# A change to a kernel

A Trainium2 kernel in Tile. Each change is traced through the code before it is run; then its result is given, and at the end why.

## The inputs

From the reference program:

~~~python
D_MODEL = 1024
BATCH = 1
SEQ = 256
DEPTH = 1
HEAD_DIM = 64
HEADS_DIFF = 4
HEADS_MOBA = 8
N_HEADS_TOTAL = HEADS_DIFF + HEADS_MOBA
DIFF_WIDTH = HEADS_DIFF * 2 * HEAD_DIM
MOBA_WIDTH = HEADS_MOBA * HEAD_DIM
MIX_WIDTH = DIFF_WIDTH + MOBA_WIDTH
IN_PROJ_WIDTH = 3 * MIX_WIDTH
DIFF_Q_BLOCK = 128
MOBA_BLOCK = 256
MOBA_TOPK = 3
MOBA_Q_CHUNK = 16
NUM_BUCKETS = 32
MAX_DISTANCE = 2048
N_GROUPS = 4
EXPERTS_PER_GROUP = 8
N_EXPERTS = N_GROUPS * EXPERTS_PER_GROUP
EXPERTS_PER_TOKEN = 2
EXPERT_HIDDEN = 256
DISPATCH_CHUNK = 256
RMS_EPS = 1e-6
NEG_INF = -1e30
DEPTH_2 = 2
N_A = DEPTH_2 // 2
N_B = DEPTH_2 - N_A
EXPAND = 2
D_INNER = EXPAND * D_MODEL
SSM_HEAD_DIM = 64
SSM_HEADS = D_INNER // SSM_HEAD_DIM
HEADS_PER_GROUP = SSM_HEADS // N_GROUPS
D_STATE = 128
CONV_K = 4
CONV_DIM = D_INNER + 2 * N_GROUPS * D_STATE
IN_PROJ_DIM = 2 * D_INNER + 2 * N_GROUPS * D_STATE + SSM_HEADS
CHUNK = 128
DT_MIN = 0.001
DT_MAX = 0.1
SB_HEAD_DIM = 64
SB_BLOCK = 128
def setup_inputs(seed=0):
    out = dict(first_inputs(seed))
    for name, value in second_inputs(seed + 1).items():
        if name != "x":
            out[name + "_2"] = value
    return out
def setup_inputs(seed=0):
    import zlib
    import numpy as np
    out = dict(_drawn_inputs(seed))
    spreads = {}
    factors = {'lambda_q1': 8.0,
     'moba_q_g': 3.306,
     'moba_k_g': 3.092,
     'm_conv_b_2': 6.623,
     'm_D_2': 2.779,
     'kv_norm_2': 4.254,
     'k_norm_2': 8.0,
     's_norm_2': 4.474,
     'q_norm_2': 8.0,
     'ple_norm_2': 6.426}
    for name, (base, spread) in spreads.items():
        noise = np.random.default_rng([zlib.crc32(name.encode()), seed]).standard_normal(out[name].shape)
        drawn = base * np.exp(spread * noise) if base else spread * noise
        out[name] = __import__('jax').numpy.asarray(drawn.astype(out[name].dtype))
    for name, factor in factors.items():
        out[name] = (out[name] * factor).astype(out[name].dtype)
    return out
~~~

## The kernel

This version passes the check below. Parts that the changes do not touch are left out, as marked.

~~~python
import math
from contextlib import ExitStack
from itertools import islice
import concourse.bass as bass
import concourse.tile as tile
from concourse import mybir
from concourse._compat import with_exitstack
F = mybir.dt.float32
R = mybir.dt.float32r
BF = mybir.dt.bfloat16
I32 = mybir.dt.int32
AF = mybir.ActivationFunctionType
OP = mybir.AluOpType
AX = mybir.AxisListType
PSUM = bass.MemoryType.PSUM
DRAM = bass.MemoryType.DRAM
ENG = mybir.EngineType
P = 128
SEQ = 256
D = 1024
EPS = 1e-6
NEG = -1e30
NE = 32
CAP = 32
SM = {}
# ... lines 26 to 31 left out
SMW = _at
CS = {}
# ... lines 34 to 38 left out
CSW = _at
W386 = 386
NKEEP = 4
NMORE = 5
NREST = 1
NHALF = 3
NHALF_C = 4
LAG = 2
CUT = 42
TURNS = (10, 12)
DELAY = 3
WARM = 8
START = (4,0,3)
POOL_HALVES = (86, 92, 94, 96, 98, 100) + tuple(range(9, 56, 4))
TAIL = (8, 3, 3, 2, 1, 3, 2, 3, 2, 6)
MOE_END = 16 + 96 + 2
def merge(*parts):
    live = [[g, n, 0] for g, n in parts]
    while live:
        live.sort(key=lambda a: a[2] / a[1])
        a = live[0]
        a[2] += 1
        try:
            next(a[0])
        except StopIteration:
            live.remove(a)
def run(*gens):
    for g in gens:
        for _ in g:
            pass
def seq(*gens):
    for g in gens:
        yield from g
class Ring:
    def __init__(self, nc, specs, last):
        self.nc, self.specs, self.last = nc, specs, last
        self.pools, self.free = {}, {}
        self.tiles, self.where, self.issued, self.used, self.ended = {}, {}, 0, 0, 0
    def add(self, name, pool, slots, bufs=None, once=False):
        self.pools[name] = (pool, bufs or slots, once)
        self.free[name] = self.free.get(name, 0) + slots
        self.fill()
    def fill(self):
        while self.issued < len(self.specs):
            i = self.issued
            names = [n for n in self.pools if self.free[n] and (n == "w" or i < self.last)]
            if not names:
                return
            name = names[0]
            pool, bufs, _ = self.pools[name]
            t = pool.tile([P, 2048], F, name=f"w{i}", tag=name, bufs=bufs)
# ... lines 90 to 94 left out
    def take(self):
        t = self.tiles.pop(self.used)
        self.used += 1
        return t
    def issue(self):
        name = self.where[self.ended]
        if not self.pools[name][2]:
            self.free[name] += 1
        self.ended += 1
        self.fill()
class Halves:
    def __init__(self, tiles):
        self.tiles = tiles
    def __getitem__(self, key):
        k = key[1]
        if isinstance(k, slice):
            return self.tiles[k.start // 4][key[0], :, key[2], key[3]]
        return self.tiles[k // 4][key[0], k % 4, key[2], key[3]]
class Dense:
    def __init__(self, nc, ring, pool, bufs, plan):
        self.nc, self.ring, self.pool, self.bufs, self.plan, self.n = nc, ring, pool, bufs, plan, 0
        self.ready, self.left, self.cur, self.half, self.behind, self.after = [], 0, None, 0, None, None
        self.pieces, self.extra = None, None
    def allow(self, units):
        self.left += 2 * units
    def refill(self):
# ... lines 121 to 125 left out
        w = self.cur[:, self.half * 1024:(self.half + 1) * 1024]
        if self.extra is not None and self.n % (self.bufs + 1) == self.bufs:
            wh, wl = self.extra[:, 0], self.extra[:, 1]
        else:
            wh = self.pool.tile([P, 2, 512], R, name="wh", tag="wh", bufs=self.bufs)
            wl = self.pool.tile([P, 2, 512], R, name="wl", tag="wl", bufs=self.bufs)
# ... lines 132 to 140 left out
        if self.pieces:
            for j, early in enumerate(self.pieces):
                i = nc.vector.tensor_tensor(wl[:, j, :], w[:, 512 * j:512 * j + 512], wh[:, j, :].bitcast(F), op=OP.subtract)
                self.after(i, early)
# ... lines 145 to 149 left out
        else:
            nc.gpsimd.tensor_tensor(wl.rearrange("p a b -> p (a b)"), w, whf.bitcast(F), op=OP.subtract)
        self.ready.append((wh, wl))
        self.left -= 1
        self.half += 1
# ... lines 155 to 157 left out
    def pop(self):
        if not self.ready:
            self.refill()
        return self.ready.pop(0)
@with_exitstack
def tile_network(ctx, tc, A, out, dbg=None):
    nc = tc.nc
    dbg = dbg or {}
    pers = ctx.enter_context(tc.tile_pool(name="pers", bufs=1))
    ringp = ctx.enter_context(tc.tile_pool(name="ringp", bufs=1, reuse_waits="tile"))
    small = ctx.enter_context(tc.tile_pool(name="small", bufs=4))
    phM = ExitStack()
    ringx = phM.enter_context(tc.tile_pool(name="ringx", bufs=1, reuse_waits="tile"))
    psum = ctx.enter_context(tc.tile_pool(name="psum", bufs=1, space=PSUM))
    phP = ExitStack()
    banks = [phP.enter_context(tc.tile_pool(name="banksA", bufs=1, space=PSUM, reuse_waits="tile"))]
    nosync = mybir.DependencyInfo(mybir.DependencyClass.NoSync, mybir.DependencyReason.DATA)
    latest = {}
    def mm(o, lhsT, rhs, **kw):
        i = nc.tensor.matmul(o, lhsT, rhs, **kw)
        key = o.tensor.name
        if key in latest:
            tc.add_manual_dep(i.ins, latest[key], nosync, reason="order within a bank")
        latest[key] = i.ins.name
        return i
    def after(late, early):
        tc.add_manual_dep(late.ins, early.ins.name, nosync, reason="order")
    def ps(tag, bufs, pool=psum):
        return pool.tile([P, 512], F, name=tag, tag=tag, bufs=bufs)
    def ps_dn():
        return ps("dn", 3, banks[0])
    def ps_at():
        return ps("at", 2, banks[0])
    def ps_tp():
        return ps("tp", 2)
    def ps_pv():
        return ps("pv", 1)
    def pool(stack, name, side="left"):
        return stack.enter_context(tc.tile_pool(name=name, bufs=1, side=side, reuse_waits="tile"))
    def dump(name, ap):
        if name in dbg:
            nc.sync.dma_start(dbg[name], ap)
# ... lines 200 to 205 left out
    x = pers.tile([P, 2, D], F, name="x")
    cst = pers.tile([P, CSW], F, name="cst")
    sm = pers.tile([P, SMW], F, name="sm")
    idg = pers.tile([P, 184], F, name="idg")
    ident, gcs = idg[:, 0:P], idg[:, P:184]
    def C(n):
        return cst[:, CS[n][0]:CS[n][1]]
    def S(n, j=0, w=1):
        return sm[:, SM[n][0] + j:SM[n][0] + j + w]
# ... lines 215 to 223 left out
    first = ringx.tile([P, 2, D], F, name="first", tag="wt", bufs=2)
    u1 = Halves([ringx.tile([P, 4, 2, SEQ], R, name=f"u1{i}", tag="wu", bufs=2) for i in range(2)])
# ... lines 226 to 231 left out
    oh = work.tile([33, 384], F, name="oh", tag="wt", bufs=2)
    nc.sync.dma_start(oh, A["oh"])
    lamv = work.tile([P, 4, 64], F, name="lamv", tag="e", bufs=3)
    nc.sync.dma_start(lamv.rearrange("p a b -> p (a b)"),
                      bass.AP(tensor=A["lam"].tensor, offset=A["lam"].offset, ap=[[0, P], [1, 256]]))
    nc.sync.dma_start(cst, A["cst"])
    ring.add("w", ringp, NKEEP - 3, NKEEP)
    ring.add("wx", ringx, NMORE)
    mhalf = pers.tile([P, 1], F, name="mhalf")
    nc.vector.memset(mhalf, -0.5)
    def keep_warm(n, behind, bank=None):
        pz = bank or ps_tp()
        for _ in range(n):
            i = nc.tensor.matmul(pz[0:1, 0:SEQ], mhalf, mhalf.to_broadcast([P, SEQ]), start=True, stop=True)
            if behind:
                tc.add_manual_dep(i.ins, behind, nosync, reason="order")
            behind = i.ins.name
        return i
    def rsqrt(ss, n, inv):
        v = small.tile([P, n], F, name="rs_v", tag=f"rs_v{n}")
        nc.vector.tensor_scalar(v, ss, inv, EPS, op0=OP.mult, op1=OP.add)
        r = small.tile([P, n], F, name="rs_r", tag=f"rs_r{n}", bufs=6 if n == 1 else 4)
        nc.gpsimd.tensor_tensor(r, v, mhalf.to_broadcast([P, n]), op=OP.pow)
        return r
    def row_scale(tok, junk, behind):
        ss = small.tile([P, 1], F, name="ss", tag="ss")
        after(nc.scalar.activation(junk, x[:, tok, :], AF.Square, accum_out=ss), behind)
        return rsqrt(ss, 1, 1.0 / D)
    waiting = {}
    def feed(t, c, outs, src=None):
        if t == 0:
            waiting[c] = [ps_tp(), ps_tp()]
        pts = waiting[c]
        if src is None:
            src = x[:, t, 512 * c:512 * c + 512]
        for b in range(4):
            i = nc.tensor.transpose(pts[b // 2][:, b % 2 * SEQ + t * P:b % 2 * SEQ + t * P + P],
                                    src[:, b * P:(b + 1) * P], ident)
        latest["turned"] = i.ins.name
        if t == 0:
            return None
        for j, dst in outs:
            for b in range(4):
                k = 4 * c + b
                p2 = pts[b // 2][:, b % 2 * SEQ:b % 2 * SEQ + SEQ]
                hi = dst[:, k, 0, :]
                i = nc.scalar.activation(hi, p2, AF.Copy, scale=gain_of(j, k))
                i2 = nc.vector.scalar_tensor_tensor(dst[:, k, 1, :], p2, gain_of(j, k), hi.bitcast(F), op0=OP.mult,
                                                    op1=OP.subtract)
        return i, i2
    def gain_of(j, k):
        return gcs[:, 8 * j + k:8 * j + k + 1]
    def new_sums():
        return small.tile([P, 4], F, name="s4", tag="s4", bufs=2)
    def squares(t, c, junk, sums, scale=1.0 / 32):
        cs = slice(512 * c, 512 * c + 512)
        nc.scalar.activation(junk, x[:, t, cs], AF.Square, scale=scale, accum_out=sums[:, 2 * t + c:2 * t + c + 1])
    def scale_of(t, r, sums, eps=EPS):
        v_ = small.tile([P, 1], F, name="v_", tag="v_")
        i = nc.vector.tensor_scalar(v_, sums[:, 2 * t + 1:2 * t + 2], sums[:, 2 * t:2 * t + 1], eps, op0=OP.add,
                                    op1=OP.add)
        nc.gpsimd.tensor_tensor(r, v_, mhalf, op=OP.pow)
        return i
    later, latest_sums = [], []
    def tick():
        for a in later:
            a[0] -= 1
        for a in [a for a in later if a[0] <= 0]:
            later.remove(a)
            a[1]()
    def nat(dense, xT, groups, evac, bank=ps_dn, by_token=False):
        for group in groups:
            acc = [bank(), bank()]
            for ui, (c, kb) in enumerate(group):
                halves_ = []
                order = ((0, 0), (1, 0), (0, 1), (1, 1)) if by_token else ((0, 0), (0, 1), (1, 0), (1, 1))
                for at, (hf, tok) in enumerate(order):
                    if len(halves_) <= hf:
                        halves_.append(dense.pop())
                    wh, wl = halves_[hf]
                    ends = ui == len(group) - 1 and hf == 1
                    for k in range(2):
                        kk = kb + 2 * hf + k
                        xh = xT[:, kk, 0, tok * P:(tok + 1) * P]
                        xl = xT[:, kk, 1, tok * P:(tok + 1) * P]
                        mm(acc[tok], xh, wh[:, k, :], start=ui + hf + k == 0, stop=False)
                        mm(acc[tok], xh, wl[:, k, :], start=False, stop=False)
                        mm(acc[tok], xl, wh[:, k, :], start=False, stop=ends and k == 1)
                        yield
                    if ends:
                        evac(tok, c, acc[tok])
                    if at % 2:
                        tick()
                        if not by_token:
                            dense.refill()
                        elif at == 3:
                            dense.refill()
                            dense.refill()
    def trans(dense, xT, evac):
        acc = [ps_dn(), ps_dn()]
        for h4 in range(4):
            wh, wl = dense.pop()
            for fp in range(2):
                for k in range(2):
                    kk = 2 * h4 + k
                    for f in range(2):
                        fs = slice((2 * fp + f) * P, (2 * fp + f + 1) * P)
                        o = acc[fp][:, f * SEQ:(f + 1) * SEQ]
                        mm(o, wh[:, k, fs], xT[:, kk, 0, :], start=kk == 0 and f == 0, stop=False, skip_group_check=True)
                        mm(o, wh[:, k, fs], xT[:, kk, 1, :], start=False, stop=False, skip_group_check=True)
                        mm(o, wl[:, k, fs], xT[:, kk, 0, :], start=False, stop=kk == 7, skip_group_check=True)
                    yield
                if h4 == 3:
                    evac(fp, acc[fp].rearrange("p (f t) -> p f t", f=2))
            tick()
            dense.refill()
    def add_into_x(tok, c, acc):
        xs_ = x[:, tok, c * 512:(c + 1) * 512]
        return nc.vector.tensor_tensor(xs_, xs_, acc, op=OP.add)
    def head_norm(p, acc, rtok, gain, dst, tok, kb, back=False):
        sq = p.tile([P, 512], F, name="sq", tag="sq", bufs=2) if p else sqs_[tok]
        nc.scalar.activation(sq, acc, AF.Square, scale=rtok)
        s8 = small.tile([P, 8], F, name="s8", tag="s8")
        sums8 = nc.vector.tensor_reduce(s8, sq.rearrange("p (h d) -> p h d", h=8), axis=AX.X, op=OP.add)
        r = rsqrt(s8, 8, 1.0 / 64)
        def scaled():
            i = nc.vector.scalar_tensor_tensor(sq.rearrange("p (h d) -> p h d", h=8),
                                               acc.rearrange("p (h d) -> p h d", h=8), rtok,
                                               r[:, :, None].to_broadcast([P, 8, 64]), op0=OP.mult, op1=OP.mult)
            after(i, latest_sums[0])
        latest_sums[:] = [sums8]
        later.append([1, scaled])
        def turned():
            pt = ps_tp()
            for b in range(4):
                nc.tensor.transpose(pt[:, b * P:(b + 1) * P], sq[:, b * P:(b + 1) * P], ident)
            p4 = pt.rearrange("p (b t) -> p b t", b=4)
            nc.scalar.activation(dst[:, kb:kb + 4, tok * P:(tok + 1) * P], p4[:, :, ::-1] if back else p4, AF.Copy,
                                 scale=gain)
        later.append([DELAY, turned])
    dense = Dense(nc, ring, whl, NHALF - 1, ())
    dense.extra = ringx.tile([P, 2, 2, 512], R, name="whl", tag="wn", bufs=1)
    dense.allow(16)
    keep_warm(START[0], None, ps_pv())
    dense.refill()
    for c in range(2):
        for t in range(2):
            last = feed(t, c, [(0, u1)])
            if c == 0 and START[1 + t]:
                keep_warm(START[1 + t], latest["turned"], ps_pv())
        dense.refill()
    r1 = [row_scale(t, first[:, 0, :], last[0]) for t in range(2)]
    ring.add("wt", ringx, 2)
    gcol = pers.tile([P, 4], F, name="gcol")
    qT = {}
    qk = ringx.tile([P, 2, 4, SEQ], F, name="qk", tag="wq", bufs=1)
    qT["qd"], qT["kd"] = qk[:, 0], qk[:, 1]
    for n in ("qm", "km"):
        qT[n] = work.tile([P, 4, SEQ], F, name=n)
    vb = ringx.tile([P, 2, 1024], F, name="vb", tag="wv", bufs=1)
    vd = vb[:, 0, :].rearrange("p (t n) -> p t n", t=2)
    bias = [vb[:, 1, :].rearrange("p (h s) -> p h s", h=4)]
    wb = ringx.tile([P, 2048], F, name="wb", tag="ws", bufs=1)
    sqs_ = [wb[:, 512 * i:512 * i + 512] for i in range(2)]
    bias += [wb[:, 1024:2048].rearrange("p (h s) -> p h s", h=4), work.tile([P, 4, SEQ], F, name="bias2")]
    vm = work.tile([P, 2, 512], F, name="vm")
    yT = Halves([q.tile([P, 4, 2, SEQ], R, name=f"yT{i}", tag=f"pp{1 - i}") for i, q in enumerate((ppool, pp0))])
    def proj(names):
        for n in names:
            bank = ps_at if n == "qd" else ps_dn
            if n[0] == "v":
                dst = vd if n == "vd" else vm
                yield from nat(dense, u1, [[(0, 0), (0, 4)]],
                               lambda tok, c, acc: nc.scalar.activation(dst[:, tok, :], acc, AF.Copy, scale=r1[tok]),
                               bank, n == "vm")
            else:
                g = {"qd": gcol[:, 0:1], "kd": S("kg_d"), "qm": gcol[:, 1:2], "km": S("kg_m")}[n]
                yield from nat(dense, u1, [[(0, 0), (0, 4)]],
                               lambda tok, c, acc: head_norm(None, acc, r1[tok], g, qT[n], tok, 0, n[0] == "q"), bank,
                               n == "qm")
    exps, pairs = [], []
    def products(q, k, blk, both):
        pas = [ps_at() for _ in both]
        for cols, qs, ks in ((slice(0, P), slice(0, P), slice(0, P)), (slice(P, 384), slice(P, SEQ), slice(0, SEQ))):
            for pa, i in zip(pas, both):
                rows = slice(64 * i, 64 * i + 64)
                mm(pa[:, cols], q[rows, blk, qs], k[rows, blk, ks], start=True, stop=True)
        return pas
    def softmax(pa, b):
        e = work.tile([P, 384], F, name="e", tag="e", bufs=3)
        mx = small.tile([P, 2], F, name="mx", tag="mx")
        nc.vector.tensor_tensor_reduce(e[:, 0:P], pa[:, 0:P], b[:, P:SEQ], 1.0, -3e38, OP.add, OP.max, mx[:, 0:1])
        nc.vector.tensor_tensor_reduce(e[:, P:384], pa[:, P:384], b, 1.0, -3e38, OP.add, OP.max, mx[:, 1:2])
        nc.vector.tensor_scalar(mx, mx, -1.0, None, op0=OP.mult)
        sums = small.tile([P, 2], F, name="sums", tag="sums")
        exps.append(nc.scalar.activation(e[:, 0:P], e[:, 0:P], AF.Exp, bias=mx[:, 0:1], accum_out=sums[:, 0:1]))
        nc.scalar.activation(e[:, P:384], e[:, P:384], AF.Exp, bias=mx[:, 1:2], accum_out=sums[:, 1:2])
        ri = small.tile([P, 2], F, name="ri", tag="ri")
        nc.vector.reciprocal(ri, sums)
        return e, ri
    def scale_q(dst, src, r):
        nc.vector.tensor_scalar(dst[:, 0:P], src[:, 0:P], r[:, 0:1], None, op0=OP.mult)
        nc.vector.tensor_scalar(dst[:, P:384], src[:, P:384], r[:, 1:2], None, op0=OP.mult)
    def transposed(w):
        pt = ps_tp()
        for b in range(3):
            nc.tensor.transpose(pt[:, b * P:(b + 1) * P], w[:, b * P:(b + 1) * P], ident)
        wt = work.tile([P, 384], F, name="wt", tag="wt", bufs=2)
        nc.scalar.activation(wt, pt[:, 0:384], AF.Copy)
        return wt
    W = {}
    def diff_first(h):
        pas = products(qT["qd"], qT["kd"], h, (0, 1))
        e0, r0 = softmax(pas[0], bias[0][:, h, :])
        yield
        e1, r1_ = softmax(pas[1], bias[0][:, h, :])
        nl = small.tile([P, 2], F, name="nl", tag="nl")
        nc.vector.tensor_scalar(nl, r1_, nlam, None, op0=OP.mult)
        scale_q(e0, e0, r0)
        nc.vector.scalar_tensor_tensor(e0[:, 0:P], e1[:, 0:P], nl[:, 0:1], e0[:, 0:P], op0=OP.mult, op1=OP.add)
        nc.vector.scalar_tensor_tensor(e0[:, P:384], e1[:, P:384], nl[:, 1:2], e0[:, P:384], op0=OP.mult, op1=OP.add)
        W[h] = e0
    def forward(b, acc):
        two = [yT[:, b, i, slice(0, SEQ)].rearrange("p (t s) -> p t s", t=2) for i in range(2)]
        return two[0], two[1], acc[:, 0:SEQ].rearrange("p (t s) -> p t s", t=2)[:, :, ::-1]
    def diff_second(h):
        wt = transposed(W.pop(h))
        yield
        pv = ps_pv()
        vh = vd[:, :, h * P:(h + 1) * P]
        mm(pv[:, 0:P], wt[:, 0:P], vh[:, 0, :], start=True, stop=True)
        mm(pv[:, P:SEQ], wt[:, P:SEQ], vh[:, 0, :], start=True, stop=False)
        mm(pv[:, P:SEQ], wt[:, SEQ:384], vh[:, 1, :], start=False, stop=True)
        s2 = small.tile([P, 2], F, name="s2", tag="s2")
        o = work.tile([P, SEQ], F, name="o", tag="o", bufs=1)
        nc.scalar.activation(o[:, 0:P], pv[:, 0:P], AF.Square, accum_out=s2[:, 0:1])
        nc.scalar.activation(o[:, P:SEQ], pv[:, P:SEQ], AF.Square, accum_out=s2[:, 1:2])
        r = rsqrt(s2, 2, 1.0 / 128)
        yield
        nc.vector.tensor_tensor(o.rearrange("p (t d) -> p t d", t=2), pv[:, 0:SEQ].rearrange("p (t d) -> p t d", t=2),
                                r[:, :, None].to_broadcast([P, 2, P]), op=OP.mult)
        yield
        yield
        pt = ps_tp()
        for t in range(2):
            nc.tensor.transpose(pt[:, t * P:(t + 1) * P], o[:, t * P:(t + 1) * P], ident)
        yh, yl, yin = forward(h, pt)
        nc.scalar.activation(yh, yin, AF.Copy, scale=gcol[:, 3:4])
        nc.vector.scalar_tensor_tensor(yl, yin, gcol[:, 3:4], yh.bitcast(F), op0=OP.mult, op1=OP.subtract)
    def diff_all():
        for h in range(5):
            if h < 4:
                yield from diff_first(h)
                yield
            if h > 0:
                yield from diff_second(h - 1)
                yield
    def moba_first(h):
        if h % 2 == 0:
            pairs[:] = products(qT["qm"], qT["km"], h // 2, (0, 1))
        e, r = softmax(pairs[h % 2], bias[1 + h // 4][:, h % 4, :])
        scale_q(e, e, r)
        W[h] = e
        yield
    def pv_pair(pv, wt, i, v):
        rows = slice(64 * i, 64 * i + 64)
        nc.tensor.matmul(pv[rows, 0:SEQ], v[:, 0, :], wt[:, 0:SEQ], start=True, stop=False, skip_group_check=True)
        nc.tensor.matmul(pv[rows, P:SEQ], v[:, 1, :], wt[:, SEQ:384], start=False, stop=True, skip_group_check=True)
    def moba_all():
        pv = None
        for h in range(9):
            if h < 8:
                yield from moba_first(h)
                if h == 3:
                    ring.add("ws", ringx, 1)
            if h > 0:
                j = h - 1
                wt = transposed(W.pop(j))
                yield
                if j % 2 == 0:
                    pv = ps_pv()
                pv_pair(pv, wt, j % 2, vm[:, :, j * 64:(j + 1) * 64])
                if j % 2:
                    b = 4 + j // 2
                    yh, yl, yin = forward(b, pv)
                    nc.scalar.activation(yh, yin, AF.Copy)
                    nc.vector.tensor_tensor(yl, yin, yh.bitcast(F), op=OP.subtract)
                yield
    run(proj(["kd"]))
    dramp = phA.enter_context(tc.tile_pool(name="dramA", bufs=1, space=DRAM))
    pl = ps_at()
    mm(pl[0:12, 0:384], sm[0:33, SM["rb"][0]:SM["rb"][1]], oh, start=True, stop=True)
    lrow = work.tile([12, 384], F, name="lrow", tag="wt", bufs=2)
    nc.scalar.activation(lrow, pl[0:12, 0:384], AF.Copy)
    ldram = dramp.tile([12, 384], F, name="ldram")
    nc.gpsimd.dma_start(ldram, lrow)
    def load_bias(i):
        nc.sync.dma_start(bias[i], bass.AP(tensor=ldram.tensor, offset=ldram.offset + i * 4 * 384,
                                           ap=[[1, P], [384, 4], [1, SEQ]]))
    for i in range(3):
        load_bias(i)
    lp = work.tile([P, 2, 64], F, name="lp", tag="o", bufs=1)
    nc.vector.tensor_tensor(lp, lamv[:, 0:4:2, :], lamv[:, 1:4:2, :], op=OP.mult)
    ls2 = small.tile([P, 2], F, name="ls2", tag="ls2")
    nc.vector.tensor_reduce(ls2, lp, axis=AX.X, op=OP.add)
    le2 = small.tile([P, 2], F, name="le2", tag="le2")
    nc.scalar.activation(le2, ls2, AF.Exp)
    nlam = pers.tile([P, 1], F, name="nlam")
    lam_init = 0.8 - 0.6 * math.exp(-0.3 * 0)
    nc.vector.scalar_tensor_tensor(nlam, le2[:, 1:2], -lam_init, le2[:, 0:1], op0=OP.add, op1=OP.subtract)
    nc.vector.tensor_scalar(gcol[:, 0:1], S("qg_d"), 0.125, None, op0=OP.mult)
    nc.vector.tensor_scalar(gcol[:, 1:2], S("qg_m"), 0.125, None, op0=OP.mult)
    nc.vector.tensor_scalar(gcol[:, 2:3], S("qg_s"), 0.125, None, op0=OP.mult)
    nc.vector.tensor_scalar(gcol[:, 3:4], S("sub"), 1.0 - lam_init, None, op0=OP.mult)
    run(proj(["qd", "vd"]))
    merge((proj(["km", "qm", "vm"]), 48), (diff_all(), 32))
    dense.extra = None
    ring.add("wn", ringx, 1)
    ring.add("wq", ringx, 1)
    ring.add("wv", ringx, 1)
    ring.add("wu", ringx, 2)
    merge((nat(dense, yT, [[(0, 0)], [(1, 0)]], add_into_x), 16), (moba_all(), 24))
    ring.add("pp1", ppool, 1, once=True)
    phA.close()
    phB = ExitStack()
    ra = pool(phB, "workR")
    ring.add("xo", ra, 1, once=True)
    xTr = ra.tile([P, 8, SEQ], F, name="xTr", tag="xt", bufs=1)
    rt = sm[:, SM["rt"][0]:SM["rt"][1]].rearrange("p (k n) -> p k n", k=8)
    for k in range(8):
        nc.vector.tensor_scalar(rt[:, k, :], rt[:, k, :], gain_of(5, k), None, op0=OP.mult)
    pr = ps_pv()
    lg = pr[:, 0:72].rearrange("p (t n) -> p t n", t=2)
    r2 = [ra.tile([P, 1], F, name=f"r2{t}") for t in range(2)]
    sums = new_sums()
    cnt_b = ra.tile([P, 2 * P], BF, name="cnt_b", tag="dw", bufs=1)
    nc.scalar.activation(cnt_b, cst[:, CS["le"][0]:CS["one"][1]], AF.Copy)
    def add_and_square(t, c, acc):
        add_into_x(t, c, acc)
        squares(t, c, ra.tile([P, 512], F, name="junk", tag="oe", bufs=1), sums)
    def turn(t, c):
        if t == 0:
            waiting[c] = [ps_tp(), ps_tp()]
        for b in range(4):
            nc.tensor.transpose(waiting[c][b // 2][:, b % 2 * SEQ + t * P:b % 2 * SEQ + t * P + P],
                                x[:, t, (4 * c + b) * P:(4 * c + b + 1) * P], ident)
        if t == 0:
            return
        for b2 in range(2):
            k = 4 * c + 2 * b2
            p2 = waiting[c][b2].rearrange("p (b t) -> p b t", b=2)
            if b2:
                nc.vector.tensor_copy(xTr[:, k:k + 2, :], p2)
            else:
                nc.scalar.activation(xTr[:, k:k + 2, :], p2, AF.Copy)
    def logits(t, c):
        for k in range(4 * c, 4 * c + 4):
            mm(lg[:, t, :], xTr[:, k, t * P:(t + 1) * P], rt[:, k, :], start=k + t == 0, stop=k == 7,
               skip_group_check=True)
    for i, _ in enumerate(nat(dense, yT, [[(0, 4)], [(1, 4)]], add_and_square)):
        if i in TURNS:
            turn(TURNS.index(i), 0)
    turn(0, 1)
    logits(0, 0)
    turn(1, 1)
    logits(1, 0)
    logits(0, 1)
    logits(1, 1)
    dump("x1", x)
    for t in range(2):
        scale_of(t, r2[t], sums)
    phR.close()
    phP.close()
    phP = ExitStack()
    banks[0] = phP.enter_context(tc.tile_pool(name="banksB", bufs=1, space=PSUM, reuse_waits="tile"))
    sums_of = [[ps(f"acc{t}{c}", 1, banks[0]) for c in range(2)] for t in range(2)]
    def ps_gx():
        return ps("gx", 1, banks[0])
    mw = pool(phB, "workB")
    ring.add("pp0", pp0, 1, once=True)
    ring.add("xr", mw, NREST)
    ring.add("xt", ra, 1, once=True)
    keep_warm(WARM, latest[pr.tensor.name])
    gl, el = lg[:, :, 0:4], lg[:, :, 4:36].rearrange("p t (g e) -> p t g e", g=4)
    ones_f = C("one")
    def rt_tile(shape, name):
        return ra.tile([P] + shape, F, name=name, tag=name)
# ... lines 619 to 634 left out
    def new_disp():
        return ra.tile([P, 2, 4, CAP], F, name="disp", tag="disp", bufs=1)
# ... lines 637 to 639 left out
    before = C("before").rearrange("p (e f) -> p e f", e=8)
# ... lines 641 to 649 left out
    asg = ra.tile([P, 2, 32], BF, name="asg")
# ... lines 651 to 658 left out
    def dispatch(g):
        for t in range(2):
            i = nc.vector.tensor_tensor(disp[g][:, t], C("i1")[:, None, :].to_broadcast([P, 4, CAP]),
                                        pos[:, t, 4 * g:4 * g + 4, None].to_broadcast([P, 4, CAP]), op=OP.is_equal)
        return i
# ... lines 664 to 669 left out
    over = ra.tile([P, 1], I32, name="over")
    nc.vector.tensor_scalar(over, cmax, float(CAP), None, op0=OP.is_gt)
    oh1, oh2 = rt_tile([2, 8], "oh1"), rt_tile([2, 8], "oh2")
    after(nc.vector.tensor_scalar(oh1, rank, 0.0, None, op0=OP.is_equal), d0)
    after(nc.vector.tensor_scalar(oh2, rank, 1.0, None, op0=OP.is_equal), d0)
    wo1, wo2 = rt_tile([2, 8], "wo1"), rt_tile([2, 8], "wo2")
    m1, m2 = rt_tile([2], "m1"), rt_tile([2], "m2")
    after(nc.vector.tensor_reduce(m1, e8, axis=AX.X, op=OP.max), d0)
# ... lines 678 to 685 left out
    for t in range(2):
        exps.append(nc.scalar.activation(dm[:, t:t + 1], dm[:, t:t + 1], AF.Exp, scale=r2[t]))
    w1 = rt_tile([2], "w1")
    nc.vector.scalar_tensor_tensor(w1, dm, 1.0, sg, op0=OP.add, op1=OP.mult)
# ... lines 690 to 699 left out
    def overflow():
        flag = nc.values_load(over[0:1, 0:1], min_val=0, max_val=1)
        with tc.If(flag > 0):
            xTr = ra.tile([P, 8, SEQ], F, name="oxTr", tag="xt", bufs=1)
            for t in range(2):
                xn = mw.tile([P, D], F, name="oxn", tag="xg", bufs=1)
# ... lines 706 to 712 left out
            with tc.For_i(0, 8, 1) as gv:
                for e4 in range(4):
                    wdn = ra.tile([P, 2, 2, 512], F, name="owdn", tag="xo", bufs=1)
# ... lines 716 to 719 left out
                    for k2 in range(4):
                        wgu = mw.tile([P, 2, 512], F, name="owgu", tag="xg", bufs=1)
                        nc.gpsimd.dma_start(wgu, A["wgu"][bass.ds(gv, 1), 2 * k2:2 * k2 + 2, :, e4 * 512:(e4 + 1) * 512]
                                          .rearrange("o k p n -> p (o k) n"))
                        for t in range(2):
                            for k in range(2):
                                mm(pgs[t], xTr[:, 2 * k2 + k, t * P:(t + 1) * P], wgu[:, k, :],
                                   start=k2 + k == 0, stop=k2 == 3 and k == 1)
                    wc = rt_tile([2, 32], "wc")
                    w2c = rt_tile([2], "w2c")
# ... lines 730 to 733 left out
                    for t in range(2):
                        pg_ = pgs[t]
                        sl = mw.tile([P, 256], F, name="osl", tag="sl", bufs=1)
# ... lines 737 to 741 left out
                        hT = mw.tile([P, 2, P], F, name="ohT", tag="hT", bufs=1)
                        nc.scalar.activation(hT, pt[:, 0:SEQ].rearrange("p (k t) -> p k t", k=2), AF.Copy)
                        for c in range(2):
# ... lines 745 to 747 left out
                            oe = ra.tile([P, 512], F, name="ooe", tag="oe", bufs=1)
                            nc.scalar.activation(oe, po, AF.Copy, scale=w2c[:, t:t + 1])
                            mm(sums_of[t][c], ident, oe, start=False, stop=False, skip_group_check=True)
    def combine_T(g):
        dw = ra.tile([P, 2, 4, CAP], F, name="dw", tag="dw", bufs=1)
        nc.vector.tensor_tensor(dw, disp[g],
                                we[:, :, 4 * g:4 * g + 4, None].to_broadcast([P, 2, 4, CAP]), op=OP.mult)
        pt = ps_tp()
        for t in range(2):
            nc.tensor.transpose(pt[:, t * P:(t + 1) * P], dw[:, t].rearrange("p e c -> p (e c)"), ident)
        cmb = mw.tile([P, 2, P], F, name="cmb", tag="cmb", bufs=1)
        nc.vector.tensor_scalar(cmb.rearrange("p t s -> p (t s)"), pt[:, 0:SEQ], 0.0, None, op0=OP.is_gt)
        sw = small.tile([P, 1], F, name="sw", tag="sw")
        nc.vector.tensor_reduce(sw, pt[:, 0:SEQ], axis=AX.X, op=OP.add)
        return cmb, sw
    def gather(g, j, xg):
        cut = 2 if g == 0 else 4
        pgs = [ps_gx()]
        if g == 0:
            pgs.append(ps_tp())
        for b in range(4):
            pg_ = pgs[b // cut]
# ... lines 770 to 780 left out
    def slot_scale(g):
        pt = ps_tp()
        for t in range(2):
            mm(pt[:, 0:1], disp[g][:, t].rearrange("p e c -> p (e c)"), r2[t], start=t == 0, stop=t == 1)
        rs = small.tile([P, 1], F, name="rs", tag="rs")
        nc.vector.tensor_copy(rs, pt[:, 0:1])
        return rs
    def new_xg():
        return mw.tile([P, 8, P], F, name="xg", tag="xg", bufs=1)
    pp, pT = [], []
    def load_pT(i):
        pT.append(mw.tile([P, 2, SEQ], F, name="pT", tag="pT", bufs=1))
        nc.gpsimd.dma_start(pT[i], A["pT"][:, i])
    def ple_proj(i):
        pp.append((pp0, ppool)[i].tile([P, 2, D], F, name=f"pp{i}", tag=f"pp{i}"))
        w = ring.take().rearrange("p (k n) -> p k n", k=2)
        for t in range(2):
            for c in range(2):
                pp_ = ps_gx()
                for k in range(2):
                    mm(pp_, pT[i][:, k, t * P:(t + 1) * P], w[:, k, c * 512:(c + 1) * 512], start=k == 0, stop=k == 1)
                nc.scalar.activation(pp[i][:, t, c * 512:(c + 1) * 512], pp_, AF.Copy, scale=0.5)
        ring.issue()
# ... lines 804 to 806 left out
    def in_turn(i):
        if "experts" in latest:
            after(i, latest["experts"])
        latest["experts"] = i
        return i
    def warm(g, j):
        if g == 7 and TAIL[j]:
            latest["experts"] = keep_warm(TAIL[j], latest["experts"].ins.name, ps_gx())
    def next_xg(g):
        if g == 7:
            return xg
        disp.append(new_disp())
        dispatch(g + 1)
        t = new_xg()
        for j in range(2):
            gather(g + 1, j, t)
        return t
# ... lines 824 to 826 left out
    for g in range(8):
        pgu = ps_pv()
        for k in range(8):
            if g == 0 and k == 2:
                gather(0, 1, xg)
            w = ring.take()
# ... lines 833 to 840 left out
        sl = mw.tile([P, 256], F, name="sl", tag="sl", bufs=1)
# ... lines 842 to 850 left out
        hT = mw.tile([P, 2, P], F, name="hT", tag="hT", bufs=1)
        nc.vector.tensor_copy(hT, pt[:, 0:SEQ].rearrange("p (k t) -> p k t", k=2))
        for c in range(2):
# ... lines 854 to 862 left out
            oe = ra.tile([P, 512], F, name="oe", tag="oe", bufs=1)
            nc.scalar.activation(oe, po, AF.Copy, scale=sw)
            for t in range(2):
# ... lines 866 to 868 left out
                if g == 7:
                    added = add_into_x(t, c, sums_of[t][c])
                    squares(t, c, xg[:, 0:4, :].rearrange("p a b -> p (a b)"), sums)
            if c:
                warm(g, 9)
            if g != 1 and c == 0:
                xg = next_xg(g)
        if g == 1:
# ... lines 877 to 891 left out
    banks[0] = phP.enter_context(tc.tile_pool(name="banksC", bufs=1, space=PSUM, reuse_waits="tile"))
    dump("x2", x)
    whl = pool(ctx, "whlC")
    dense = Dense(nc, ring, whl, NHALF_C, POOL_HALVES)
    dense.after = after
    dense.allow(len(specs) - ring.used)
    phC, phT = ExitStack(), ExitStack()
    uw = pool(ctx, "halves")
    cw = pool(phC, "workC")
    tw = pool(phT, "tmpC", "right")
    def halves(name):
        return Halves([uw.tile([P, 4, 2, SEQ], R, name=f"{name}{i}", tag=f"u{i}", bufs=1) for i in range(2)])
    u = halves("uC")
    rC = [small.tile([P, 1], F, name="rC", tag="rC") for _ in range(2)]
    for t in range(2):
        summed = scale_of(t, rC[t], sums)
    dense.pieces = [added, summed]
    dense.refill()
    for c in range(2):
        xn = [tw.tile([P, 512], F, name="xn", tag="xn", bufs=4) for _ in range(2)]
# ... lines 912 to 916 left out
    for _ in range(NHALF_C - 3):
        dense.refill()
    dense.behind = None
    def time_steps():
        wdh = tw.tile([P, 8, 32], R, name="wdh")
        wdl = tw.tile([P, 8, 32], R, name="wdl")
# ... lines 923 to 930 left out
        dta, dtr, dtu, dtl, dtd = (tw.tile([32, SEQ], F, name=n) for n in ("dta", "dtr", "dtu", "dtl", "dtd"))
# ... lines 932 to 939 left out
        ea = small.tile([32, 1], F, name="ea", tag="ea")
# ... lines 941 to 944 left out
        def turned():
            pt = ps_tp()
            for t in range(2):
                nc.tensor.transpose(pt[:, 32 * t:32 * t + 32], dts[:, t * P:(t + 1) * P], ident[0:32, 0:32])
                nc.tensor.transpose(pt[:, 64 + 32 * t:96 + 32 * t], acum[:, t * P:(t + 1) * P], ident[0:32, 0:32])
            nc.vector.tensor_copy(dtn, pt[:, 0:64].rearrange("p (t h) -> p t h", t=2))
            nc.vector.tensor_copy(acn, pt[:, 64:128].rearrange("p (t h) -> p t h", t=2))
        later.append([6, turned])
    dts = cw.tile([32, SEQ], F, name="dts")
    acum = cw.tile([32, SEQ], F, name="acum")
    dramc = phC.enter_context(tc.tile_pool(name="dramC", bufs=1, space=DRAM))
    adram = dramc.tile([32, SEQ], F, name="adram")
    dtn = cw.tile([P, 2, 32], F, name="dtn")
    acn = cw.tile([P, 2, 32], F, name="acn")
    cwh = cw.tile([P, 136], F, name="cwh")
    nc.vector.tensor_scalar(cwh[:, 0:120], sm[:, SM["cw"][0]:SM["cb"][1]], 0.5, None, op0=OP.mult)
    nc.vector.tensor_scalar(cwh[:, 120:136], sm[:, SM["yg"][0]:SM["yg"][1]], 0.5, None, op0=OP.mult)
    raws = [cw.tile([P, 2, 3 + SEQ], F, name=f"raw{i}") for i in range(2)]
    for r_ in raws:
        nc.vector.memset(r_[:, :, 0:3], 0.0)
    BT = cw.tile([P, 4, SEQ], F, name="BT")
    CT = cw.tile([P, 4, SEQ], F, name="CT")
    xsT, szT, yTg, rg = {}, {}, {}, {}
    def conv(blk, dst):
        def evac(fp, acc):
            raw = raws[fp]
            nc.scalar.activation(raw[:, :, 3:3 + SEQ], acc, AF.Copy)
            v = cw.tile([P, 2, SEQ], F, name="cv", tag="cv", bufs=2)
# ... lines 973 to 979 left out
            th = cw.tile([P, 2, SEQ], F, name="th", tag="th", bufs=2)
# ... lines 981 to 983 left out
    def gate_z(dst):
        def evac(fp, acc):
            th = cw.tile([P, 2, SEQ], F, name="th", tag="th", bufs=2)
            nc.scalar.activation(th, acc, AF.Tanh, scale=0.5)
            nc.vector.scalar_tensor_tensor(dst[:, 2 * fp:2 * fp + 2, :], th, 1.0, acc, op0=OP.add, op1=OP.mult)
        return evac
    def xz(g):
        xsT[g] = cw.tile([P, 4, SEQ], F, name="xsT", tag="xsT", bufs=2)
        yield from trans(dense, u, conv(8 + 4 * g, xsT[g]))
        szT[g] = cw.tile([P, 4, SEQ], F, name="szT", tag="szT", bufs=2)
        yield from trans(dense, u, gate_z(szT[g]))
    mask = cst[:, CS["le"][0]:CS["le2"][1]]
    def ssd(g):
# ... lines 997 to 999 left out
        cbm = sw.tile([P, 384], F, name="cbm", tag="cbm", bufs=2)
        nc.vector.tensor_tensor(cbm, pa[:, 0:384], mask, op=OP.mult)
        yield
        xdt = sw.tile([P, 2, 512], F, name="xdt", tag="xdt", bufs=2)
# ... lines 1004 to 1011 left out
        yT_ = sw.tile([P, 4, 2, SEQ], R, name="yTg", tag="yTg", bufs=2)
        M, eb = {}, {}
        def first(b):
            if b % 2 == 0:
                eb[0] = sw.tile([P, 4, SEQ], F, name="eb", tag="eb", bufs=3)
                nc.sync.dma_start(eb[0], bass.AP(tensor=adram.tensor, offset=adram.offset + (8 * g + 2 * b) * SEQ,
                                                 ap=[[0, P], [SEQ, 4], [1, SEQ]]))
            e = sw.tile([P, 2, 384], F, name="eM", tag="eM", bufs=2)
# ... lines 1020 to 1027 left out
        sqs = sw.tile([P, SEQ], F, name="sqs", tag="sqs", bufs=2)
        def second(b):
# ... lines 1030 to 1033 left out
            y = sw.tile([P, SEQ], F, name="y", tag="y", bufs=2)
            nc.vector.scalar_tensor_tensor(y, xsT[g][:, b, :], S("dsk", 4 * g + b), py[:, 0:SEQ], op0=OP.mult, op1=OP.add)
            nc.vector.tensor_tensor(y, y, szT[g][:, b, :], op=OP.mult)
            sq = sw.tile([P, SEQ], F, name="ysq", tag="ysq", bufs=2) if b else sqs
# ... lines 1038 to 1044 left out
        def sum_up():
            pss = ps_tp()
            for t in range(2):
                mm(pss[:, t:t + 1], sqs[:, t * P:(t + 1) * P], ones_f[:, 0:1], start=True, stop=True)
            rg[g] = rsqrt(pss[:, 0:2], 2, 0.25 / 512)
        for b in range(5):
# ... lines 1051 to 1053 left out
            if b > 0:
                second(b - 1)
                yield
        later.append([1, sum_up])
        yTg[g] = yT_
        yield
    def m_out(g, then=None):
        def evac(tok, c, acc):
            xs_ = x[:, tok, c * 512:(c + 1) * 512]
            nc.vector.scalar_tensor_tensor(xs_, acc, rg[g][:, tok:tok + 1], xs_, op0=OP.mult, op1=OP.add)
            if then:
                then(tok, c)
        yield from nat(dense, yTg[g], [[(0, 0)], [(1, 0)]], evac)
    run(trans(dense, u, conv(0, BT)))
    time_steps()
    phT.close()
    sw = pool(phC, "ssdC", "right")
    run(trans(dense, u, conv(4, CT)), xz(0))
    merge((xz(1), 32), (ssd(0), 12))
    merge((seq(xz(2), m_out(0)), 48), (ssd(1), 12))
    merge((seq(xz(3), m_out(1)), 48), (ssd(2), 12))
    merge((m_out(2), 16), (ssd(3), 12))
    up, sums = halves("uP"), new_sums()
    def to_ple0(tok, c):
        feed(tok, c, [(3, up)])
        squares(tok, c, cw.tile([P, 2, SEQ], F, name="cv", tag="cv", bufs=2).rearrange("p a b -> p (a b)"), sums, 1.0 / 16)
    run(m_out(3, to_ple0))
    phC.close()
    dump("h1", x)
    def ple(i, up, sums, then):
        hr = []
        for t in range(2):
            r = small.tile([P, 1], F, name="hr", tag="rC")
            scale_of(t, r, sums, 4 * EPS)
            hr.append(r)
        def evac_part(tok, cs, acc):
            th = dw_.tile([P, 512], F, name="pth", tag="pth", bufs=2)[:, 0:cs.stop - cs.start]
            nc.scalar.activation(th, acc, AF.Tanh, scale=hr[tok])
            nc.vector.scalar_tensor_tensor(th, th, 1.0, pp[i][:, tok, cs], op0=OP.add, op1=OP.mult)
            nc.vector.tensor_tensor(x[:, tok, cs], x[:, tok, cs], th, op=OP.add)
        def evac(tok, c, acc):
            evac_part(tok, slice(c * 512, (c + 1) * 512), acc)
            then(tok, c)
        if i == 0:
            yield from nat(dense, up, [[(0, 0), (0, 4)], [(1, 0), (1, 4)]], evac)
            return
        yield from nat(dense, up, [[(0, 0), (0, 4)]], evac)
        ws = []
        for tok, cs in ((0, slice(512, 1024)), (1, slice(512, 768)), (1, slice(768, 1024))):
            acc = ps_dn()[:, 0:cs.stop - cs.start]
            wc = slice(cs.start - 512, cs.stop - 512)
            for hf in range(4):
                if len(ws) <= hf:
                    ws.append(dense.pop())
                wh, wl = ws[hf]
                for k in range(2):
# ... lines 1110 to 1119 left out
    def junk():
        return dw_.tile([P, 512], F, name="junk", tag="junk", bufs=1)
    phD = ExitStack()
    dw_ = pool(phD, "workD")
    uk = dw_.tile([P, 8, 2, SEQ], R, name="uk", tag="uk", bufs=1)
    us = dw_.tile([P, 8, 2, SEQ], R, name="us")
    mneg = dw_.tile([P, W386], F, name="mneg", tag="junk", bufs=1)
    nc.sync.dma_start(mneg, A["mneg"])
    scm = dw_.tile([P, W386], F, name="scm")
    nc.sync.dma_start(scm, A["scm"])
    ident_r = dw_.tile([P, P], R, name="ident_r")
    nc.vector.tensor_copy(ident_r, ident)
    mneg_r = dw_.tile([P, W386], R, name="mneg_r")
    nc.vector.tensor_copy(mneg_r, mneg)
    sums_k = new_sums()
    def to_stick(tok, c):
        feed(tok, c, [(1, uk), (2, us)])
        squares(tok, c, junk(), sums_k)
    run(ple(0, up, sums, to_stick))
    ph0.close()
    dump("h2", x)
    rk = [small.tile([P, 1], F, name="rk", tag="rk") for t in range(2)]
# ... lines 1142 to 1144 left out
    for t in range(2):
        r = small.tile([P, 1], F, name="rkh", tag="rk")
        nc.vector.tensor_scalar(r, rk[t], 0.5, None, op0=OP.mult)
        rkh.append(r)
    sd = pool(phD, "stick", "right")
    kT = dw_.tile([P, 8, SEQ], F, name="kT")
    qT2 = dw_.tile([P, 8, SEQ], F, name="qT2")
    v = dw_.tile([P, 2, D], F, name="v")
    sgT = dw_.tile([P, 8, SEQ], F, name="sgT")
    rrow = dw_.tile([P, SEQ], F, name="rrow")
    pt = ps_tp()
    for t in range(2):
        diag = dw_.tile([P, P], F, name="diag", tag="diag", bufs=2)
# ... lines 1158 to 1161 left out
    def kchunk(c):
        yield from nat(dense, uk, [[(0, 0), (0, 4)]],
                       lambda tok, _, acc: head_norm(dw_, acc, rk[tok], S("kg_s"), kT, tok, 4 * c), ps_dn, c > 0)
    def qchunk(c):
        yield from nat(dense, us, [[(0, 0), (0, 4)]],
                       lambda tok, _, acc: head_norm(dw_, acc, rk[tok], gcol[:, 2:3], qT2, tok, 4 * c),
                       ps_dn if c else ps_at, c > 0)
    def vchunk(c):
        yield from nat(dense, uk, [[(0, 0), (0, 4)]],
                       lambda tok, _, acc: nc.scalar.activation(v[:, tok, c * 512:(c + 1) * 512], acc, AF.Copy,
                                                                scale=rk[tok]), ps_dn, c > 0)
    last_tanh = []
    def gchunk(c):
        def evac(fp, acc):
            gt = sgT[:, 4 * c + 2 * fp:4 * c + 2 * fp + 2, :]
            nc.vector.tensor_tensor(gt, acc, rrow[:, None, :].to_broadcast([P, 2, SEQ]), op=OP.mult)
            th = dw_.tile([P, 2, SEQ], F, name="gth", tag="pth", bufs=2)
            last_tanh.append(nc.scalar.activation(th, gt, AF.Tanh))
            nc.vector.scalar_tensor_tensor(gt, th, 1.0, gt, op0=OP.add, op1=OP.mult)
        yield from trans(dense, us, evac)
    WS = {}
    def act(*a, **kw):
        i = nc.scalar.activation(*a, **kw)
        tc.add_manual_dep(i.ins, tables.ins.name, nosync, reason="tables")
    def stick_first(h):
# ... lines 1187 to 1192 left out
        e = sd.tile([P, W386], F, name="se", tag="se", bufs=2)
# ... lines 1194 to 1196 left out
        sp = sd.tile([P, W386], F, name="sp", tag="sp", bufs=2)
        nc.vector.scalar_tensor_tensor(sp, z, 0.0, e, op0=OP.max, op1=OP.add)
        w = sd.tile([P, W386], F, name="swt_", tag="sw", bufs=LAG + 1)
        nc.vector.scalar_tensor_tensor(w, z, 0.0, e, op0=OP.min, op1=OP.subtract)
        cum = sd.tile([P, W386], F, name="cum", tag="cum", bufs=2)
# ... lines 1202 to 1205 left out
    def stick(c):
        wts = []
        for h in range(8 * c, 8 * c + 8 + LAG):
# ... lines 1209 to 1211 left out
            if h >= 8 * c + LAG:
                j = h - LAG
                w = WS.pop(j)
                pt = ps_tp()
                for b, at in enumerate((0, 129, 129 + P)):
                    nc.tensor.transpose(pt[:, b * P:(b + 1) * P], w[:, at:at + P], ident)
                wts.append(sd.tile([P, 384], F, name="swt", tag="swt", bufs=3))
                nc.scalar.activation(wts[-1], pt[:, 0:384], AF.Copy)
                yield
                if j % 2:
# ... lines 1222 to 1229 left out
                    o = sd.tile([P, SEQ], F, name="so", tag="so", bufs=2)
# ... lines 1231 to 1233 left out
                    yield
    run(kchunk(0), qchunk(0), gchunk(0), gchunk(1), vchunk(0))
    tables = nc.scalar.preload_act_table_set("natural_log_exp_and_others")
    for i in last_tanh:
        tc.add_manual_dep(tables.ins, i.ins.name, nosync, reason="tables")
    rest = seq(kchunk(1), qchunk(1), vchunk(1), nat(dense, oT, [[(0, 0)], [(1, 0)]], add_into_x))
    merge((islice(rest, CUT), CUT), (stick(0), 20))
    merge((rest, 64 - CUT), (stick(1), 20))
    up1 = dw_.tile([P, 8, 2, SEQ], R, name="up1", tag="uk", bufs=1)
    sums = new_sums()
    def to_ple1(tok, c, acc):
        add_into_x(tok, c, acc)
        feed(tok, c, [(4, up1)])
        squares(tok, c, junk(), sums, 1.0 / 16)
    run(nat(dense, oT, [[(0, 4)], [(1, 4)]], to_ple1))
    dump("h3", x)
    def store(tok, c):
        cs = slice(c * 512, (c + 1) * 512)
        nc.sync.dma_start(out[tok * P:(tok + 1) * P, cs], x[:, tok, cs])
    run(ple(1, up1, sums, store))
    phD.close()
    phP.close()
# ... lines 1256 to 1258 left out
    def put(n, a):
        c[:a.shape[0], CS[n][0]:CS[n][0] + a.shape[1]] = a
# ... lines 1261 to 1289 left out
def _layouts(a):
    import numpy as np
    def units(w):
        k, n = w.shape
        return w.reshape(k // 512, 4, P, n // 512, 512).transpose(3, 0, 2, 1, 4).reshape(-1, P, 2048)
    def rows_first(w):
        k, n = w.shape
        return w.reshape(k // 512, 4, P, n // 512, 512).transpose(0, 3, 2, 1, 4).reshape(-1, P, 2048)
    cat = np.concatenate
    L = {"x": a["x"][0], **_constants()}
# ... lines 1300 to 1311 left out
    def xz(g):
        return [units(xs[:, 512 * g:512 * g + 512]), units(z[:, 512 * g:512 * g + 512])]
# ... lines 1314 to 1324 left out
    def put(n, v):
        sm[:v.shape[0], SM[n][0]:SM[n][0] + v.shape[1]] = v
    for n, k in (("qg_d", "diff_q_g"), ("kg_d", "diff_k_g"), ("qg_m", "moba_q_g"), ("kg_m", "moba_k_g"),
                 ("qg_s", "q_norm_2"), ("kg_s", "k_norm_2")):
        put(n, np.tile(a[k].reshape(64), 2)[:, None])
# ... lines 1330 to 1343 left out
def _build(L, debug=()):
    import concourse.bacc as bacc
    nc = bacc.Bacc("TRN2", target_bir_lowering=False, num_devices=1)
    A = {n: nc.dram_tensor(f"in_{n}", v.shape, F, kind="ExternalInput").ap() for n, v in L.items()}
    wm = A["wm"].rearrange("(g k) p n -> g k p n", g=8)
    A["wgu"], A["wdn"] = wm[:, 0:8], wm[:, 8:12]
    out = nc.dram_tensor("out_0_dram", (SEQ, D), F, kind="ExternalOutput").ap()
    dbg = {n: nc.dram_tensor(f"dbg_{n}", s, F, kind="ExternalOutput").ap() for n, s in debug}
    with tile.TileContext(nc) as tc:
        tile_network(tc, A, out, dbg)
    return nc
def kernel(**inputs):
    import numpy as np
    from concourse.bass_utils import run_bass_kernel_spmd
    L = _layouts({n: np.asarray(v) for n, v in inputs.items()})
    nc = _build(L)
    r = run_bass_kernel_spmd(nc, [{f"in_{n}": v for n, v in L.items()}], core_ids=[0])
    return r.results[0]["out_0_dram"].reshape(1, SEQ, D)
~~~

## The check

Each version is built for the chip and then run in the instruction-level simulator with its race detector on. The run must end, and the outputs must be finite and agree with the reference within bounds. A version can fail by a data race, a semaphore race, a deadlock, NaN or inf, wrong values, a read of memory that it has not written, or a refusal by the build. The simulator fills memory that was never written with NaN and refuses most reads of bytes that still belong to an earlier tile. Tile gives a tile its slot at its first write; tiles of one tag take their slots in the order in which the code first writes them, while other ready work may be reordered; a deadlock over slots is found when the kernel is built.

## Change 1, to the kernel above

~~~diff
--- before.py
+++ after.py
@@ -292,7 +292,7 @@
                                     op1=OP.add)
         nc.gpsimd.tensor_tensor(r, v_, mhalf, op=OP.pow)
         return i
-    later, latest_sums = [], []
+    later, latest_sums, turns_done = [], [], []
     def tick():
         for a in later:
             a[0] -= 1
@@ -368,6 +368,7 @@
             p4 = pt.rearrange("p (b t) -> p b t", b=4)
             nc.scalar.activation(dst[:, kb:kb + 4, tok * P:(tok + 1) * P], p4[:, :, ::-1] if back else p4, AF.Copy,
                                  scale=gain)
+            turns_done.append(kb)
         later.append([DELAY, turned])
     dense = Dense(nc, ring, whl, NHALF - 1, ())
     dense.extra = ringx.tile([P, 2, 2, 512], R, name="whl", tag="wn", bufs=1)
@@ -484,7 +485,12 @@
                 yield from diff_first(h)
                 yield
             if h > 0:
-                yield from diff_second(h - 1)
+                for i, _ in enumerate(diff_second(h - 1)):
+                    if h == 4 and i == 2:
+                        while len(turns_done) < 8:
+                            yield
+                        run(moba_first(0))
+                    yield
                 yield
     def moba_first(h):
         if h % 2 == 0:
@@ -501,7 +507,8 @@
         pv = None
         for h in range(9):
             if h < 8:
-                yield from moba_first(h)
+                if h:
+                    yield from moba_first(h)
                 if h == 3:
                     ring.add("ws", ringx, 1)
             if h > 0:
~~~

### Trace

1. The hunks in order.
   - Hunk 1 adds the Python list `turns_done` beside `later` and `latest_sums`. No memory is touched.
   - Hunk 2 appends `kb` to it at the end of `turned` in `head_norm`, after the Copy into `dst[:, kb:kb + 4, ...]`.
   - Hunk 3 replaces `yield from diff_second(h - 1)` with a loop. At `h == 4`, `i == 2` it yields until eight turns are done, then runs `moba_first(0)`. This touches PSUM tag `at`, SBUF tag `e`, `W[0]`, `pairs`, `qT["qm"]`, `qT["km"]` and `bias[1]`.
   - Hunk 4 makes `moba_all` skip `moba_first(0)`.

2. Do the names resolve? `moba_first` is defined after `diff_all`, but both are locals of `tile_network`, and `diff_all()` first runs in `merge((proj(["km", "qm", "vm"]), 48), (diff_all(), 32))`, below both definitions. `turns_done` is bound before `head_norm`. The loop's `i` is local to `diff_all`. These resolve.

3. Does the count reach 8, and does 8 mean the right eight? `head_norm` is called for kd, qd, km and qm, with two tokens each, which is eight calls; vd and vm use a plain Copy. The stick section calls it again, but much later. Each call queues `later.append([DELAY, turned])` with DELAY = 3. So eight means both tokens of km and of qm have been written, with blocks 0 to 3 each (`kb` is 0).

4. When is the last one run? qm is `by_token`, so in its second unit token 0 is evacuated at `at == 1` and token 1 at `at == 3`.
   - The tick at 1 takes token 0's entry from 3 to 2.
   - The tick at 3 takes it to 1, and token 1's entry to 2.
   - vm's first tick runs token 0's `turned`; its second tick runs token 1's.
   
   vm's second tick comes after its eighth yield, hence on the 41st step of `proj`. vm has four ticks, so the queue cannot strand an entry.

5. Can the `while` spin for ever at build time? `diff_all` yields 2 for h = 0, then 7 each for h = 1, 2, 3, which is 23. The stopping place is reached at the third yield of `diff_second(3)`, about step 26. By the ratio, 26/32 corresponds to about 39/48 of `proj`, so a few extra yields occur. Each one raises the diff generator's fraction, and `merge` sorts by that, so `proj` is stepped next. Even if `proj` ends first, the count is already 8 by its step 41. The loop closes.

6. Are the reads of qm and km ordered after their writers? `products(qT["qm"], qT["km"], 0, (0, 1))` is traced only after all four `turned` calls have emitted their `nc.scalar.activation(dst[...])`. Tile therefore sees a write followed by a read and inserts the wait. Calling earlier than that would have read unwritten bytes; `while len(turns_done) < 8` is the line that closes it.

7. Is `bias[1]` written? It is `wb[:, 1024:2048]`, filled by `load_bias(1)` before this merge. The squares of `head_norm` use `wb[:, 0:512]` and `wb[:, 512:1024]`, so columns do not overlap.

8. PSUM tag `at`, two banks. The last tiles before the change point are the pair of `diff_first(3)`, read by its two `softmax` calls, both traced before `diff_second(3)`. km, qm and vm use `ps_dn`, since only `qd` takes `ps_at`. The two new tiles take both banks. `pairs[1]` stays live until `moba_first(1)`; between them `diff_second(3)` uses `tp` and the output projection uses the default `ps_dn`. The next `at` pair is made by `moba_first(2)`, after `moba_first(1)` has read the second. In code order every release precedes the next first write, so no slot cycle appears.

9. PSUM operand rules: the two heads use row groups 0–63 and 64–127. The Trainium skill's PSUM page warns that different row tiles must not write one bank at the same time. Here `pa` differs per head, hence separate banks, and both column ranges of one bank come from one row group. `start=True` twice in a bank clears bits only, and both groups are complete with `stop=True`.

10. SBUF tag `e`, three slots. Order of first writes near the place: e0(3), e1(3), then moba's e(0), then e(1). By the time e(0) is written, its slot's former owner, from head 2, has been read by `transposed(W.pop(2))` in `diff_second(2)`. e(0) is held until `moba_all` transposes it at h = 1. In that span only e(1) is written, and the transposes of e0(3) were traced at the start of `diff_second(3)`. No shortage arises.

11. Could `W[0]` collide with the diff entry of the same key? `diff_second(0)` popped `W[0]` at h = 1, and `W.pop(3)` has run before `i == 0` of the last head. The new store is the sole entry. In `moba_all`, h = 0 does nothing; at h = 1, `moba_first(1)` takes `pairs[1]` because `h % 2` is 1 and does not overwrite `pairs`; then `W.pop(0)` returns the early tile.

12. What of `diff_second(3)` interrupted at its third yield? `o` (tag `o`, one slot) is already scaled; `pv` has been read for the last time. The pause holds `o` only, and its transposes follow after the fourth yield. `turned` takes `tp` banks meanwhile, none held by the paused generator, since `pt` is taken later. The wait does not depend on a held slot.

13. Later releases: `ring.add("ws", ringx, 1)` at h = 3 still follows the traced reads of `bias[1]` by heads 0 to 3. `ring.add("wq")` and `ring.add("wv")` concern qk and vb, which moba head 0 does not read (its bias is in `wb`). `exps` keeps its length and its order. `moba_all` has one yield fewer than 24, which alters only the merge's pace.

14. Left-out lines in `refill` and `fill` are not altered. The small tags `mx`, `sums` and `ri` have four slots and short lives. The arithmetic of head 0 is identical, only traced earlier.

15. Weighing: no fault was found on any schedule. The riskiest new access is the early read of `qT["qm"]` and `qT["km"]`, closed by `while len(turns_done) < 8` and the append after the last Copy; next is the long hold of an `at` bank, closed by the absence of any other `ps_at` before `moba_first(2)`. The forecast is that the version passes.

Verdict before the run: it passes the check (chance of passing: 92 in 100).

### Result

The version passed the check.

## Why change 1 passed

A near version read memory that it had not written, or went out of bounds:

~~~text
RuntimeError: Attempt to read data for sbuf tensor qm_198 (id: 41) accessed memory that's uninitialized
~~~

From that version to this one:

~~~diff
--- before.py
+++ after.py
@@ -293,5 +293,5 @@
         nc.gpsimd.tensor_tensor(r, v_, mhalf, op=OP.pow)
         return i
-    later, latest_sums = [], []
+    later, latest_sums, turns_done = [], [], []
     def tick():
         for a in later:
@@ -369,4 +369,5 @@
             nc.scalar.activation(dst[:, kb:kb + 4, tok * P:(tok + 1) * P], p4[:, :, ::-1] if back else p4, AF.Copy,
                                  scale=gain)
+            turns_done.append(kb)
         later.append([DELAY, turned])
     dense = Dense(nc, ring, whl, NHALF - 1, ())
@@ -486,5 +487,7 @@
             if h > 0:
                 for i, _ in enumerate(diff_second(h - 1)):
-                    if h == 4 and i == 3:
+                    if h == 4 and i == 2:
+                        while len(turns_done) < 8:
+                            yield
                         run(moba_first(0))
                     yield
@@ -555,5 +558,5 @@
     ring.add("wv", ringx, 1)
     ring.add("wu", ringx, 2)
-    merge((nat(dense, yT, [[(0, 0)], [(1, 0)]], add_into_x), 16), (moba_all(), 23))
+    merge((nat(dense, yT, [[(0, 0)], [(1, 0)]], add_into_x), 16), (moba_all(), 24))
     ring.add("pp1", ppool, 1, once=True)
     phA.close()
~~~

The place most easily broken is the early `run(moba_first(0))`: its `products(qT["qm"], qT["km"], h // 2, (0, 1))` reads all 256 token columns. The last writer is the `turned` closure of qm's token 1, which `later` holds for DELAY = 3 ticks.

qm is `by_token`, so token 1 is evacuated just before its last tick. vm's second tick therefore runs that closure, on the 41st step of `proj`.

In the near version the call stood at `i == 3`, the 27th step of `diff_all`. `merge` starts that step when `diff_all` is at 26/32 = 39/48, so `proj` has run about 39 or 40 steps. The read was then traced before its writer existed, and Tile had nothing to order it behind. The message names `qm_198` as uninitialized; token 1's half is the likely part.

Here `while len(turns_done) < 8: yield` returns control to `merge` until all eight `turned` calls of kd, qd, km and qm have emitted their Copies. The loop ends because `proj` reaches step 41 of 48 regardless.

The deciding rule comes from the code and the message: a read must be traced after its writer for Tile to order it.

On a chip. No chip run of this version is shown, and a pass in the simulator leaves that open.

The trace in hindsight. The forecast was right. Steps 3 to 6 decided it: eight calls, the last on step 41 of `proj`, and a loop that cannot end sooner. Recounted: 2 + 3 × 7 = 23 yields, the stop at step 26, and 23 yields left in `moba_all`. Step 5's "a few extra yields" comes to two. Step 10 assumes which `e` slot is reused, which no printed line fixes; the pass settles that no build deadlock followed in the `e` or `at` slots. Step 14 leaves `refill` and `fill` aside as unaltered.

To carry over. When a generator's work is pulled ahead of its old place in a merge, count the steps at which delayed closures emit the writes it reads, and look for a line that holds the read until the last of them has been traced.
